# A change to a kernel

A Trainium2 kernel in raw Bass. Each change is traced through the code before it is run; then its result is given, and at the end why.

## The inputs

From the reference program:

~~~python
D_MODEL = 1024
BATCH = 1
SEQ = 512
DEPTH = 2
DEC_BATCH = 8
DEC_SEQ = 8
PAST_LEN = 1024
PAGE_SIZE = 128
N_A_LAYERS = DEPTH // 2
N_B_LAYERS = DEPTH - N_A_LAYERS
RET_HEADS = 4
RET_DK = D_MODEL // RET_HEADS
RET_DV = 2 * D_MODEL // RET_HEADS
RET_CHUNK = 128
NSA_HEADS = 16
NSA_GROUPS = 4
HEADS_PER_GROUP = NSA_HEADS // NSA_GROUPS
HEAD_DIM = D_MODEL // NSA_HEADS
CMP_BLOCK = 32
CMP_STRIDE = 16
CMP_HIDDEN = HEAD_DIM
SEL_BLOCK = 64
N_SELECT = 16
N_LOCAL = 2
WINDOW = 512
Q_BLOCK = 64
D_FF = 2816
ROPE_THETA = 10000.0
EPS = 1e-6
NEG = -1e30
BIG = 1e9
N_ROWS = 4
kernel_name = 'yoco_retnet_nsa_macaron_step'
~~~

The reference program's inputs, by name, type and shape:

~~~text
x_prompt: float32 [1, 512, 1024]
x_sample: float32 [8, 8, 1024]
state_ret: float32 [1, 8, 4, 256, 512]
cache_kv: float32 [80, 128, 4, 4, 64]
cache_win: float32 [8, 512, 2, 4, 64]
page_table: int32 [8, 8]
ffn_norm: float32 [2, 2, 1024]
ffn_w_in: float32 [2, 2, 1024, 5632]
ffn_w_out: float32 [2, 2, 2816, 1024]
ret_norm: float32 [1, 1024]
ret_w_in: float32 [1, 1024, 6144]
ret_w_out: float32 [1, 2048, 1024]
kv_norm: float32 [1024]
kv_w: float32 [1024, 1536]
k_norm: float32 [3, 64]
cmp_w1: float32 [2, 2048, 64]
cmp_b1: float32 [2, 64]
cmp_w2: float32 [2, 64, 64]
cmp_pe: float32 [2, 32, 64]
nsa_norm: float32 [1, 1024]
nsa_w_in: float32 [1, 1024, 1072]
q_norm: float32 [1, 64]
nsa_w_out: float32 [1, 1024, 1024]
~~~

## The kernel

This version passes the check below. Parts that the changes do not touch are left out, as marked.

~~~python
from contextlib import ExitStack
import numpy as np
import concourse.bass as bass
from concourse import mybir
ALU = mybir.AluOpType
ACT = mybir.ActivationFunctionType
AX_X = mybir.AxisListType.X
F32 = mybir.dt.float32
F32R = mybir.dt.float32r
I32 = mybir.dt.int32
ds = bass.ds
P = 128
D = 1024
KT = D // P
PT, SB, SQ = 512, 8, 8
ST = SB * SQ
NT = PT + ST
HALF = NT // 2
FF = 2816
FT = FF // P
FH = FT // 2
RH, DK, DV = 4, 256, 512
# ... lines 23 to 25 left out
PAST, PAGE, NPHYS = 1024, 128, 80
NPG = PAST // PAGE
SEL = 64
NSEL = PAST // SEL
NC_P, NC_S = 31, 63
WIN = 512
# ... lines 32 to 34 left out
UA = KT * P
UB = FH * P
FFN_UNITS, FFN_USES = 2 * (2 * FH + KT), 2 * (FH + KT // 2)
RU, RU0, RU1 = 16, 9, 8
STAGES = ["ffn0", "ret", "ffn1", "kv", "ffn2", "nsa", "ffn3"]
UNITS = {"ret": RH * RU, "kv": 12, "nsa": 18}
USES = {"ret": (RH * RU0, RH * RU1), "kv": (5, 4), "nsa": (8, 8)}
def running(count):
    at, out = 0, {}
# ... lines 44 to 47 left out
U0, _ = running(lambda s: UNITS.get(s, FFN_UNITS))
# ... lines 49 to 51 left out
class Chain:
    def __init__(self, eng, sem):
        self.eng, self.sem, self.base, self.n = eng, sem, 0, 0
    def step(self, ins):
        ins.then_inc(self.sem, 1)
        self.n += 1
    def wait(self):
        self.eng.wait_ge(self.sem, self.base + self.n)
    def link(self, ins):
        self.step(ins)
        self.wait()
# ... lines 63 to 69 left out
def trunk_program(nc, a, o):
    with ExitStack() as ctx:
        def sb(stack, name, shape, dt=F32):
            return stack.enter_context(nc.sbuf_tensor(name, shape, dt))
        def sem(name):
            return ctx.enter_context(nc.semaphore(name))
# ... lines 76 to 81 left out
        ones_v, rot, ident, same = (mats[:, i, :] for i in range(4))
# ... lines 83 to 85 left out
        xf = sb(ctx, "x_normed", [P, 2, NT])
# ... lines 87 to 89 left out
        pgt = sb(ctx, "page_table", [1, SB * NPG], I32)
        rb = sb(ctx, "stats_broadcast", [P, 2, 5, P])
# ... lines 92 to 109 left out
        with kvp:
            k_t = sb(kvp, "k_T", [P, 4, NT])
            v_tok = sb(kvp, "v_tok", [P, 5, 512])
# ... lines 113 to 118 left out
            with ExitStack() as s:
                xh_f, xl_f = sb(s, "xh_f", [P, KT, NT], F32R), sb(s, "xl_f", [P, KT, NT], F32R)
                hh, hl = sb(s, "hh", [P, FH, NT], F32R), sb(s, "hl", [P, FH, NT], F32R)
                sg = sb(s, "silu_gate", [P, NT])
                hf = sb(s, "h_full", [P, NT])
            with ExitStack() as s:
                kraw = sb(s, "kv_raw", [P, 8, NT])
                parts_k = sb(s, "head_parts_k", [P, 4, NT])
                pg0 = sb(s, "cmp_pages_0", [P, NPG, 512])
# ... lines 128 to 131 left out
                with ExitStack() as s2:
                    xh_k = sb(s2, "xh_k", [P, KT, NT], F32R)
                    xl_k = sb(s2, "xl_k", [P, KT, NT], F32R)
                pages_in = [pg0, sb(s, "cmp_pages_1", [P, NPG, 512])]
# ... lines 136 to 140 left out
            with ExitStack() as s:
# ... lines 142 to 144 left out
                kp = sb(s, "k_pages", [P, NPG, 2, PAGE])
                cmask = sb(s, "cmp_mask", [P, 2, 4, NC_P])
                smask = sb(s, "new_key_mask", [P, SB, 64])
                wmask = sb(s, "window_mask", [P, 8])
                iot = sb(s, "block_numbers", [P, 14])
                ovl = sb(s, "overlap", [NC_S, 14])
                vp = sb(s, "v_pages", [P, NPG, 256])
                with ExitStack() as s2:
                    xh_n = sb(s2, "xh_n", [P, KT, NT], F32R)
                    xl_n = sb(s2, "xl_n", [P, KT, NT], F32R)
                    parts_n = sb(s2, "head_parts_n", [P, 4, NT])
                    sel_e = sb(s2, "gate_rows", [ST, SB, P])
                    sel_m = sb(s2, "gate_mask", [P, 48])
                    gw = sb(s2, "gates_by_row", [P, SB, 48])
                ah, al = sb(s, "ah", [P, KT, NT], F32R), sb(s, "al", [P, KT, NT], F32R)
                with ExitStack() as s2:
                    cm_r = sb(s2, "unit_and_causal", [P, 2, P], F32R)
                    pr = sb(s2, "probs", [P, 2, 2, PT])
                    prt = sb(s2, "probs_T", [P, 2, 2, PT])
                    c64 = sb(s2, "cmp_stats", [P, 2, 64])
                    vcr = sb(s2, "vc_by_tile", [P, 256])
                    stat = sb(s2, "att_stats", [P, 2, 2, 2])
                    sums = sb(s2, "att_sums", [P, 4, 2])
                    ls = sb(s2, "att_gates", [P, 2, 2])
                with ExitStack() as s2:
                    kw = sb(s2, "k_window", [P, 2, WIN])
                    vw = sb(s2, "v_window", [P, 4, 256])
# ... lines 172 to 178 stand in the diff
                    sst2 = sb(s2, "sample_stats", [P, 16])
# ... lines 180 to 187 stand in the diff
                    for t in (oh_r, ol_r))
        pm, og = xf, sq[:, :, 0:DV]
        rb_flat = rb.rearrange("p a i d -> p (a i d)")
        ssb = rb_flat[:, 0:5 * P].rearrange("p (c i) -> p c i", c=5)
        qm = rb_flat[:, 5 * P:9 * P].rearrange("p (t b j i) -> p t b j i", t=2, b=2, j=4)
        def padded(t):
            first = rq[:, t, PT:PT + 1]
            return bass.AP(first.tensor, first.offset, [first.ap[0], [2 * SQ, 4], [1, 32]])
        rb_rows = rb.rearrange("p a i d -> p (a i) d")
        pct = [over_resting(atab, P, KT), over_resting(rb_rows, P, KT)]
        pc = prt.rearrange("p a g c -> p (a g c)")
        pc_valid = pc.rearrange("p (b c) -> p b c", c=32)[:, :, 0:NC_P]
        q_flat, v_flat = q.rearrange("p t c -> p (t c)"), v_tok.rearrange("p t c -> p (t c)")
        kps = [kp[:, :, :, :], q_flat[:, 0:NPG * 2 * PAGE].rearrange("p (j g c) -> p j g c", j=NPG, g=2)]
        kps_flat = [kp.rearrange("p j g c -> p j (g c)"),
                    q_flat[:, 0:NPG * 2 * PAGE].rearrange("p (j c) -> p j c", j=NPG)]
        vps = [vp[:, :, :], q_flat[:, 2048:2048 + NPG * 256].rearrange("p (j c) -> p j c", j=NPG)]
        kws = [kw[:, :, :], v_flat[:, 0:2 * WIN].rearrange("p (g c) -> p g c", g=2)]
        vws = [vw[:, :, :], v_flat[:, 1024:2048].rearrange("p (k c) -> p k c", k=4)]
        ps = ctx.enter_context(nc.psum_tensor("ps", [P, 8, 512], F32))
# ... lines 208 to 215 left out
        phase = sem("phase_done")
# ... lines 217 to 224 left out
        consts = [(gain, "gain"), (mats, "mats"), (mcol, "mcol"), (causal, "causal"), (pgt, "pt")]
# ... lines 226 to 228 left out
        def barrier(eng, n):
            eng.drain().then_inc(phase, 1)
            eng.wait_ge(phase, 4 * n)
        def split_high(act, u, slot, size, after=True):
# ... lines 233 to 235 left out
            act.activation(wh[:, slot, 0:size], wf[:, slot, 0:size], ACT.Copy).then_inc(hi_ready, 1)
# ... lines 237 to 240 left out
        def add_squares(dve, ready, n_ready, used, n_used, slot):
# ... lines 242 to 244 left out
            dve.tensor_tensor(r[:, :], r[:, :], sq[:, slot, :], ALU.add).then_inc(used, 1)
# ... lines 246 to 249 left out
        def square(act, m, k, slot, row):
# ... lines 251 to 253 left out
            act.activation(row, x[:, ds(k, 1), :].rearrange("p o c -> p (o c)"), ACT.Square).then_inc(sq_ready, 1)
        def add_square(dve, m, j, slot):
            q_ = roots_before(m)
            first = isinstance(j, int) and j == 1
# ... lines 258 to 263 left out
        def by_token_pe(pe, n, bank=7):
# ... lines 265 to 268 left out
        def by_token_act(act, n, bank=7):
            act.wait_ge(rt_sum, rt_before(n) + 1)
            act.activation(rt[:, 0:4], ps[:, bank, 0:4], ACT.Copy).then_inc(rt_ready, 1)
            act.activation(rt[0:ST, 4:5], ps[0:ST, bank, 4:5], ACT.Copy).then_inc(rt_ready, 1)
# ... lines 273 to 275 left out
        def high(act, xh, g0, k):
            act.activation(xh[:, k, :], x[:, k, :], ACT.Copy, scale=gain[:, g0 + k:g0 + k + 1]).then_inc(xh_ready, 1)
        def norm_act(act, n, m, xh, g0):
# ... lines 279 to 286 left out
            else:
                s = STAGES[m]
                act.wait_ge(w_used, U0[s])
# ... lines 290 to 363 left out
        def ffn_pe(pe, f, s, n, m):
            for h in range(2):
# ... lines 366 to 378 left out
                pe.wait_ge(h_ready, FH * (2 * f + h + 1))
                take_block(pe, ub + 22, 0, f0 + FH)
                for k in range(FH):
                    if k == FH - 1:
                        pe.wait_ge(h_ready, 1 + FH * (2 * f + h + 1))
# ... lines 384 to 388 left out
        def ffn_act(act, ca, f, s, n, m, last):
            stored(act, f)
            norm_act(act, n, m, xh_f, G_FFN + 8 * f)
            for h in range(2):
# ... lines 393 to 399 left out
                def outs(i, more=True):
# ... lines 401 to 404 left out
                    if end:
                        for k in range(1 if last_i else 2):
                            act.wait_ge(free[k], (F0, F1)[k][s] + 15 * h + FH + i + 1)
                            first = isinstance(i, int) and i == k == 0
# ... lines 409 to 419 left out
        def ffn_dve(dve, cv, f, s, n, m, last):
            stored(dve, f)
            norm_dve(dve, cv, n, m, xh_f, xl_f, G_FFN + 8 * f)
            for h in range(2):
                ub, f0, f1 = U0[s] + 30 * h, F0[s] + 15 * h, F1[s] + 15 * h
                def pair(j, size):
                    u = ub + 2 * j
                    dve.wait_ge(w_used, u + 1)
                    if not (isinstance(j, int) and f == h == j == 0):
                        dve.wait_ge(h_ready, 1 + FH * (2 * f + h) + j)
# ... lines 430 to 432 left out
                    dve.wait_ge(sg_ready, FH * (2 * f + h) + j + 1)
# ... lines 434 to 437 left out
                    dve.tensor_tensor(hl[:, ds(j, 1), :], hf[:, :].unsqueeze(1),
                                      hh[:, ds(j, 1), :].bitcast(F32), ALU.subtract).then_inc(h_ready, 1)
# ... lines 440 to 481 left out
        def past(eng, s, n):
            if n > 0:
                eng.wait_ge(s, n)
# ... lines 485 to 488 left out
        def head_pe(pe, h):
            u0, a0, a1 = head_at(h)
            more = h + 1 < RH
# ... lines 492 to 512 left out
            def scores(c):
                b = S_BANK[c]
                c0, m = TILES[c]
                for t in range(2):
                    asks = rq[:, t, c0:c0 + m] if c < 4 else padded(t)
                    pe.matmul(ps[0:m, b, 0:P], rk[:, t, c0:c0 + m], asks, start=(t == 0), stop=(t == 1))
                for t in range(2):
                    mm = pe.transpose(ps[0:m, b, P + P * t:2 * P + P * t], rk[:, t, c0:c0 + m], ident)
                mm.then_inc(s_done, 1)
# ... lines 522 to 618 left out
        def ret_act(act, ca):
            norm_act(act, N_RET, 1, xh_r, G_RET)
            def taken(u, slot, to):
                act.wait_ge(w_used, u + 1)
                act.activation(wide(to), bank2(2 * slot), ACT.Copy).then_inc(free[slot], 1)
# ... lines 624 to 628 left out
        def head_act(act, h, taken):
            u0, a0, a1 = head_at(h)
            more = h + 1 < RH
# ... lines 632 to 638 left out
            act.activation(rv[0:ST, 4, :], ps[0:ST, 0, :], ACT.Copy, scale=rt[0:ST, 4:5]).then_inc(free[0], 1)
            for t in range(4):
                act.activation(rv[:, t, :], ps[:, 4 + t, :], ACT.Copy, scale=rt[:, t:t + 1]).then_inc(v_ready, 1)
            act.wait_ge(v_ready, 4 * h + 4)
            act.activation(rvh[:, :, :], rv[:, 0:4, :], ACT.Copy).then_inc(vh_ready, 1)
# ... lines 644 to 647 left out
            def copied(n, slot):
# ... lines 649 to 651 left out
                act.activation(on[:, slot, :], ps[:, 7, :], ACT.Copy).then_inc(o_copied, 1)
# ... lines 653 to 656 left out
            def high(c):
                act.wait_ge(og_mid, 5 * h + c + 1)
                c0, m = TILES[c]
                act.activation(oh_r[:, :, c0:c0 + m], og[:, c % 2, 0:4 * m].rearrange("p (v m) -> p v m", v=4),
                               ACT.Copy).then_inc(og_high, 1)
# ... lines 662 to 694 left out
        def head_dve(dve, cv, h):
            u0, a0, a1 = head_at(h)
            more = h + 1 < RH
# ... lines 698 to 702 left out
            def scores(n):
                c = ORDER[n]
                b = S_BANK[c]
                dve.wait_ge(s_done, 5 * h + n + 1)
                m = TILES[c][1]
                dec = rdec if c < 4 else rsdec
                cv.step(dve.tensor_tensor(ssb[0:m, c, :], ps[0:m, b, 0:P], dec[:, h, :], ALU.mult))
                keys = ps[0:m, b, P:3 * P]
                if c == 4:
                    for n in range(4):
                        ins = dve.tensor_scalar(km[:, n, :], keys, rcol[0:m, 1 + n, h:h + 1], None, ALU.mult)
                        if n < 3:
                            cv.step(ins)
                    ins.then_inc(sk_ready, 1)
                else:
                    cv.link(dve.tensor_scalar(kth[:, c, :], keys, rcol[:, 0, h:h + 1], None, ALU.mult))
                    dve.scalar_tensor_tensor(ktl[:, c, :], keys, rcol[:, 0, h:h + 1],
                                             kth[:, c, :].bitcast(F32), ALU.mult, ALU.subtract
                                             ).then_inc(sk_ready, 1)
            def carried(c):
# ... lines 723 to 727 left out
                else:
                    dve.wait_ge(o_done, 6 * h + 2 + c)
                    dve.scalar_tensor_tensor(state[:, :, :], state[:, :, :], rcol[:, 5, h:h + 1], two,
                                             ALU.mult, ALU.add).then_inc(st_done, 1)
# ... lines 732 to 765 left out
            def updated(odd, t, bank):
                dve.wait_ge(up_done, 4 * h + 2 * odd + t + 1)
                dve.scalar_tensor_tensor(sst[:, :, t, :], sst[:, :, t, :], rcol[:, 6, h:h + 1],
                                         ps[:, bank:bank + 4, :], ALU.mult, ALU.add).then_inc(up_new, 1)
# ... lines 770 to 811 left out
            dve.tensor_tensor(on[:, 2, :], on[:, 2, :], ps[:, 7, :], ALU.add).then_inc(o_added, 1)
# ... lines 813 to 820 left out
            for i in range(4):
                u = u0 + 10 + 2 * more + i
                for k in range(2):
# ... lines 824 to 830 left out
                    dve.tensor_tensor(t, t, bank2(2 * k), ALU.add).then_inc(free[k], 1)
# ... lines 832 to 903 left out
        def item_sums_pe(pe, j, bank, form=BY_TOKEN):
# ... lines 905 to 910 left out
        def item_spread_pe(pe, j, b0, b1, form=BY_TOKEN):
            pe.wait_ge(hq_wide, j + 1)
            past(pe, hq_out, j)
            for t, (c0, m) in enumerate(form[0]):
                out = ps[:, b0, c0:c0 + m] if c0 < 512 else ps[:, b1, 0:m]
                mm = pe.matmul(out, rb[0:m, j % 2, t, :], ident[0:m, 0:m], start=True, stop=True)
# ... lines 917 to 922 left out
        def item_square_act(act, j, raw, n=NT):
            past(act, hq_sum, j - 1)
            act.activation(sq[:, j % 2, 0:n], raw, ACT.Square).then_inc(hq_sq, 1)
        def item_root_act(act, j, bank, form=BY_TOKEN):
# ... lines 927 to 932 left out
        def item_widen_dve(dve, cv, j):
            dve.wait_ge(hq_root, 2 * j + 2)
            past(dve, hq_spread, j - 1)
            cv.link(dve.reciprocal(st[:, j % 2, :, :], st[:, j % 2, :, :]))
            dve.tensor_copy(rb[:, j % 2, :, :].rearrange("p i (w d) -> p i w d", w=2),
                            st[:, j % 2, :, :].unsqueeze(3).to_broadcast([P, 5, 2, DH])).then_inc(hq_wide, 1)
        def item_normed_dve(dve, cv, j, b0, b1, raw, col, part, form=BY_TOKEN):
            dve.wait_ge(hq_spread, j + 1)
            past(dve, hq_rot, j - 1)
# ... lines 942 to 945 left out
            past(dve, hq_out, j)
        def item_cos_dve(dve, cv, j, part):
            cv.step(dve.tensor_tensor(part[:, 2, :], part[:, j % 2, :], atab[:, 0, :], ALU.mult))
        def item_out_dve(dve, cv, j, b0, b1, part, out):
            dve.wait_ge(hq_rot, j + 1)
            past(dve, hq_out, j)
            for b, cols, at in BY_TOKEN[2]:
                cv.step(dve.tensor_tensor(part[:, 3, cols], ps[:, (b0, b1)[b], at], atab[:, 1, cols], ALU.mult))
            cv.wait()
            dve.tensor_tensor(out, part[:, 2, :], part[:, 3, :], ALU.add).then_inc(hq_out, 1)
            dve.wait_ge(hq_out, j + 1)
        def past_cos_dve(dve, cv, j, part, nc_, n):
# ... lines 958 to 960 left out
            cv.step(dve.tensor_tensor(rows(part[:, 2, 0:n]), rows(part[:, j % 2, 0:n]), table, ALU.mult))
        def past_out_dve(dve, cv, j, bank, part, nc_, n, out):
# ... lines 963 to 965 left out
            past(dve, hq_out, j)
            table = ctab[:, 1, 0:nc_].unsqueeze(1).to_broadcast([P, n // nc_, nc_])
            cv.step(dve.tensor_tensor(rows(part[:, 3, 0:n]), rows(ps[:, bank, 0:n]), table, ALU.mult))
            cv.wait()
            dve.tensor_tensor(out, part[:, 2, 0:n], part[:, 3, 0:n], ALU.add).then_inc(hq_out, 1)
# ... lines 971 to 976 stand in the diff
            sem(n) for n in ("cmp_product", "cmp_next_ready", "cmp_hidden_ready", "cmp_gelu_ready",
                             "kc_product", "vc_product", "kc_raw_ready", "vc_taken"))
        UK, N_KV = U0["kv"], 3
        KV_BARRIER, ATT_BARRIER = 1, 2
# ... lines 981 to 985 left out
        def chunks_of(e):
            return (NC_P, 32) if batch_of(e) is None else (NC_S, 64)
        def kv_pe(pe):
            first_pair_pe(pe, UK, (F0["kv"], F1["kv"]), xh_k, xl_k, 3)
            item_sums_pe(pe, 0, 6)
            for i in range(2, 8):
# ... lines 992 to 995 left out
                unit_pe(pe, UK + i, i % 2, (F0, F1)[i % 2]["kv"] + i // 2, KT, xh_k, xl_k, between)
# ... lines 997 to 1006 left out
                elif i == 5:
                    pe.wait_ge(kv_tabs, 16 * 5)
            pe.wait_ge(free[0], F0["kv"] + 4)
# ... lines 1010 to 1021 left out
                                           start=(k == 0 and n == 0), stop=(k == KT - 1 and n == 2))
                mm.then_inc(w_used, 1)
            barrier(pe, KV_BARRIER)
            def hidden(e):
                b = batch_of(e)
# ... lines 1027 to 1033 stand in the diff
                        if b is None:
                            rhs, ch = xp[:, v, :, t, :], 32
                        else:
                            rhs, ch = pages_in[b % 2][:, :, v * 256:(v + 1) * 256].rearrange(
                                "p j (g t c) -> p t g j c", g=G, t=8)[:, t], 64
                        mm = pe.matmul(ps[:, SLOTS[e % 2][v], 0:G * ch], w1[:, v, t, :], rhs,
                                       start=(t == 0), stop=(t == 7))
                    mm.then_inc(cp_h, 1)
            def out(e):
                nc_, _ = chunks_of(e)
                pe.wait_ge(cp_ge, 2 * e + 2)
                past(pe, ck_ready, e)
                past(pe, vc_taken, e)
# ... lines 1047 to 1073 left out
        def kv_act(act, ca):
            norm_act(act, N_KV, 3, xh_k, G_KV)
            for i in range(8):
                split_high(act, UK + i + 2, i % 2, UA)
                if i < 4:
                    act.wait_ge(free[i % 2], (F0, F1)[i % 2]["kv"] + 1 + i // 2)
# ... lines 1080 to 1083 left out
            act.activation(cb[:, :, 0], ps[DH:P, 4, 1:4:2], ACT.Copy).then_inc(pos_ready, 1)
# ... lines 1085 to 1088 left out
            act.activation(v_tok[0:ST, 4, :], ps[0:ST, 0, :], ACT.Copy, scale=rt[0:ST, 4:5]).then_inc(free[0], 1)
# ... lines 1090 to 1092 left out
            barrier(act, KV_BARRIER)
            def taken(e):
                row = 0 if batch_of(e) is None else batch_of(e) + 1
                n = 2 * chunks_of(e)[0]
                act.wait_ge(cp_kc, e + 1)
                act.activation(ck[:, row, 0:n], ps[:, 2, 0:n], ACT.Copy).then_inc(ck_ready, 1)
            for e in range(N_CMP):
                nc_, ch = chunks_of(e)
                for v in range(2):
                    act.wait_ge(cp_h, 2 * e + v + 1)
# ... lines 1103 to 1121 left out
        def kv_dve(dve, cv):
# ... lines 1123 to 1138 left out
            dve.tensor_tensor(cb[:, :, 1], cb[:, :, 1], gain[0:DH, G_B1:G_B1 + 2], ALU.add
# ... lines 1140 to 1142 left out
            barrier(dve, KV_BARRIER)
            for par in range(2):
                for g in range(2):
                    for v in range(2):
                        src = kraw[g * DH:(g + 1) * DH, 2 * v:2 * v + 2, 0:PT].rearrange(
# ... lines 1148 to 1151 left out
            def taken(e):
                b, (nc_, _) = batch_of(e), chunks_of(e)
                out_v = vc_p[:, :] if b is None else vc_s[:, b, :]
# ... lines 1155 to 1162 left out
            for e in range(N_CMP):
                nc_, ch = chunks_of(e)
                for v in range(2):
                    dve.wait_ge(cp_p1, 2 * e + v + 1)
                    dve.tensor_tensor(
# ... lines 1168 to 1170 left out
                        ALU.add).then_inc(cp_hid, 1)
# ... lines 1172 to 1184 left out
        def kv_pool(pool, cg):
            pool.wait_ge(free[0], F0["kv"])
            pool.wait_ge(free[1], F1["kv"])
            for t, name in ((atab, "atab"), (ctab, "ctab")):
                pool.dma_start(t[:], a[name]).then_inc(kv_tabs, 16)
            for t, name in ((w1, "w1"), (w2, "w2"), (pe_t, "pe")):
                pool.dma_start(t[:], a[name]).then_inc(kv_tabs, 16)
            def batch(b, s, products=None):
# ... lines 1193 to 1199 stand in the diff
            batch(0, 0)
            pool.wait_ge(free[0], F0["kv"] + 4)
            pool.wait_ge(free[1], F1["kv"] + 4)
            pool.dma_start(o["kv_fm"][:, 0:4, :], kraw[:, 0:4, :]).then_inc(kv_sent, 16)
            barrier(pool, KV_BARRIER)
            pool.dma_start(o["kv_fm"][:, 4:8, :], k_t[:, :, :]).then_inc(kv_sent, 16)
            pool.dma_start(o["kv_tok"][:, 0:4, :], v_tok[:, 0:4, :]).then_inc(kv_sent, 16)
            pool.dma_start(o["kv_tok"][0:ST, 4, :], v_tok[0:ST, 4, :]).then_inc(kv_sent, 16)
            batch(1, 1)
# ... lines 1209 to 1214 stand in the diff
        gate_ready, gsel_done, gs_ready = sem("gates_ready"), sem("gate_rows_done"), sem("sample_gates_ready")
        gs_mid, gate_tabs = sem("gates_masked"), sem("gate_tables_in")
        def q_pe(pe):
            first_pair_pe(pe, UN, (F0["nsa"], F1["nsa"]), xh_n, xl_n, 5)
            item_sums_pe(pe, I_Q, 6)
# ... lines 1220 to 1249 left out
            for b in range(SB):
                mm = pe.matmul(ps[:, 2, 48 * b:48 * b + 48], sel_e[:, b, :], gt[0:ST, 4, :],
# ... lines 1252 to 1309 left out
        def past(eng, s, n):
            if n > 0:
                eng.wait_ge(s, n)
        def half(g):
            return slice(DH * g, DH * (g + 1))
        def att_pe(pe):
            def scores(n):
                t, i, j = part(n)
                past(pe, a_exp, n - 1)
                if n == 0:
                    pe.wait_ge(m_ready, 2)
                w = P * (i + 1)
                k = t // 4 + 2 * j
                for g in range(2):
                    pe.matmul(ps[:, 2 * j + g, 0:w], q[half(g), t, i * P:(i + 1) * P], k_t[half(g), k, 0:w],
                              start=True, stop=False, skip_group_check=True)
                for g in range(2):
                    mm = pe.matmul(ps[:, 2 * j + g, i * P:w], cm_r[:, 0, :], cm_r[:, 1, :], start=False,
                                   stop=True, skip_group_check=True)
                mm.then_inc(a_s, 1)
# ... lines 1330 to 1338 left out
            def values(n):
                t, i, j = part(n)
                pe.wait_ge(a_ptv, n + 1)
                pe.wait_ge(a_pta, n + 1)
                if i == j == 0:
                    past(pe, a_o, t - 1)
                def to(g):
                    return ps[half(g), 6 + t % 2, i * P:(i + 1) * P]
                def group(g):
                    return (2 * (t // 4) + g) * DH
                if j == 0:
                    rows = slice(32 * i, 32 * i + 32)
                    for g in range(2):
                        pe.matmul(to(g), vcr[rows, group(g):group(g) + DH], pct[g][rows, t, :], start=True,
                                  stop=False, skip_group_check=True)
                for k in range(i + 1):
                    for g in range(2):
                        c0 = 256 * j + group(g)
                        mm = pe.matmul(to(g), v_tok[:, k, c0:c0 + DH], prt[:, n % 2, g, k * P:(k + 1) * P],
                                       start=False, stop=(j == 1 and k == i), skip_group_check=True)
                mm.then_inc(a_v, 1)
# ... lines 1360 to 1384 left out
        def att_act(act, ca):
            def probs(n):
# ... lines 1387 to 1401 left out
            def high(t):
                act.wait_ge(a_v, 8 * t + 8)
                act.activation(ah[:, t, 0:PT], ps[:, 6 + t % 2, :], ACT.Copy).then_inc(a_high, 1)
            act.activation(cm_r[:, 0, :], ident, ACT.Copy).then_inc(m_ready, 1)
            act.activation(cm_r[:, 1, :], causal[:, :], ACT.Copy).then_inc(m_ready, 1)
            act.wait_ge(c_x, 1)
            act.activation(pc_valid, pc_valid, ACT.Exp, scale=SCALE).then_inc(c_e, 1)
# ... lines 1409 to 1420 left out
        def att_dve(dve, cv):
# ... lines 1422 to 1426 left out
            def scaled(n):
# ... lines 1428 to 1432 left out
                for g in range(2):
                    row = pr[:, j, g, 0:P * (i + 1)]
# ... lines 1435 to 1482 left out
        def att_pool(pool, cg):
# ... lines 1484 to 1486 left out
            for i in range(4):
                ins = pool.tensor_copy(vcr[32 * i:32 * i + NC_P, :], vc_p[:, :])
                if i < 3:
                    cg.link(ins)
# ... lines 1491 to 1497 left out
        N_IN = 16 * (NPG + 1)
        smp_tabs, win_sent, qa_ready, qb_ready = (sem(n) for n in (
            "sample_tables_in", "window_sent", "block_diagonal_ready", "batch_q_ready"))
        (pc_s, pc_x, pc_e, pc_p, pc_t, c_ti, c_tp, c_imp, c_v, c_o) = (sem(f"past_cmp_{n}") for n in (
            "scores", "shifted", "exp", "probs", "turned", "importance_taken", "probs_taken", "importance",
            "values", "o_ready"))
        (b_s, b_mx, b_exp, b_t1, b_t1v, b_t1a, b_v1, b_t2, b_t2v, b_t2a, b_v2, b_o, b_ot) = (
            sem(f"sample_{n}") for n in (
                "scores", "max", "exp", "turned1", "taken1_v", "taken1_a", "values1", "turned2", "taken2_v",
                "taken2_a", "values2", "o_ready", "o_turned"))
        def smp_pe(pe):
# ... lines 1509 to 1520 left out
            for b in range(SB):
                mm = pe.transpose(ps[0:NC_S, 2 + b // 4, b % 4 * P:(b % 4 + 1) * P], pcs[:, b, :], ident)
# ... lines 1523 to 1528 left out
            for b in range(SB):
                for g in range(G):
                    mm = pe.matmul(ps[32 * g:32 * g + 32, 0, b * DH:(b + 1) * DH], prob_t[:, b, 32 * g:32 * g + 32],
                                   vc_s[:, b, g * DH:(g + 1) * DH], start=True, stop=True, tile_position=(0, 32 * g))
            mm.then_inc(c_v, 1)
            pe.wait_ge(c_o, 1)
            def scores(b, s, turn):
                pe.wait_ge(qb_ready, b + 1)
                pe.wait_ge(kin[s], N_IN * (turn + 1))
                pe.nop(nofuse=True)
                for h in range(2):
                    for g in range(2):
                        pe.matmul(ps[64 * g:64 * g + 64, h, :], qb[:, s, g, :], kps[s][:, 4 * h:4 * h + 4, g, :],
                                  start=True, stop=True)
                for g in range(2):
# ... lines 1544 to 1589 stand in the diff
                    batch(2 * bp + s, s, bp)
            batch(SB - 2, 0, SB // 2 - 1)
            batch(SB - 1, 1, SB // 2 - 1, False)
            pe.wait_ge(b_o, 1 + SB)
            for b in range(SB):
# ... lines 1595 to 1620 stand in the diff
            dve.wait_ge(smp_tabs, 16 * 4)
            def over(t, n):
                return t.unsqueeze(2).to_broadcast([P, SB, n])
            dve.wait_ge(pc_s, 1)
            first = ps[:, 5, 0:SB * NC_S].rearrange("p (b c) -> p b c", b=SB)
            cv.link(dve.tensor_reduce(cst[:, 0, :], first, AX_X, ALU.max))
            dve.tensor_tensor(pcs[:, :, :], first, over(cst[:, 0, :], NC_S), ALU.subtract).then_inc(pc_x, 1)
            dve.wait_ge(pc_e, 1)
            cv.link(dve.tensor_reduce(cst[:, 1, :], pcs[:, :, :], AX_X, ALU.add))
# ... lines 1630 to 1639 left out
            cv.link(dve.tensor_reduce(cst[:, 1, :], dtmp[:, 1], AX_X, ALU.max))
            cv.link(dve.tensor_tensor(dtmp[:, 0], numbers, over(cst[:, 1, :], 14), ALU.is_equal))
            cv.link(dve.tensor_scalar(drop[:, :, 1:15], dtmp[:, 0], NEG, None, ALU.mult))
            dve.wait_ge(c_v, 1)
            cv.link(dve.tensor_tensor(oa[:, :, :], ps[:, 0, :].rearrange("p (b c) -> p b c", b=SB), over(gs[:, :, 0], DH),
# ... lines 1645 to 1651 stand in the diff
                past = slc[:, 0:PAST].rearrange("p (s t) -> p s t", s=NSEL)
# ... lines 1653 to 1660 stand in the diff
            def batch(b, more=True):
# ... lines 1662 to 1676 stand in the diff
                dve.scalar_tensor_tensor(to, ps[:, 5, DH:2 * DH], sst2[:, 15:16], to, ALU.mult, ALU.add
                                         ).then_inc(b_o, 1)
            maxima(0)
            cv.loop(SB - 1, 2 + 6 + 1, batch)
            batch(SB - 1, False)
            dve.wait_ge(b_ot, 1)
            for g in range(2):
                cv.step(dve.tensor_copy(
# ... lines 1685 to 1687 left out
            cv.link(dve.tensor_copy(ah[:, :, PT:NT], os_))
            cv.step(dve.tensor_tensor(al[:, :, PT:NT], os_, ah[:, :, PT:NT].bitcast(F32), ALU.subtract))
        def diagonal_pool(pool, cg):
            cg.link(pool.memset(qbd, 0.0))
            for g in range(2):
                rows = slice(g * DH, (g + 1) * DH)
                for t in range(2):
                    ins = pool.tensor_copy(
                        qbd[rows, :, t, 32 * g:32 * g + 32].rearrange("p b (h q) -> p h b q", h=HG),
                        q[rows, t * HG:(t + 1) * HG, PT:NT].rearrange("p h (b q) -> p h b q", b=SB))
                    ins.then_inc(qa_ready, 1)
                pool.wait_ge(qa_ready, 2 * g + 2)
        def values_pool(pool, b, s):
            for j in range(NPG):
                page = pool.value_load(pgt[0:1, ds(b * NPG + j, 1)], min_val=0, max_val=NPHYS - 1)
                pool.dma_start(vps[s][:, j, :], a["pages_v"][ds(page, 1)].rearrange("o p c -> p (o c)")
                               ).then_inc(vin[s], 16)
        def smp_pool(pool):
            def diagonal(b, s):
                pool.tensor_copy(qb[:, s, :, :].rearrange("p t r -> p (t r)"),
                                 qbd[:, ds(b, 1)].rearrange("p o t r -> p (o t r)")).then_inc(qb_ready, 1)
            diagonal(0, 0)
            diagonal(1, 1)
            pool.dma_start(vws[0], a["win_v"][0]).then_inc(vin[0], 16)
            values_pool(pool, 1, 1)
            pool.dma_start(vws[1], a["win_v"][1]).then_inc(vin[1], 16)
            def batch(b, s):
                pool.wait_ge(b_s, 1 + b + 1)
                pool.nop(nofuse=True)
                diagonal(b + 2, s)
                pool.wait_ge(b_v1, b + 1)
                pool.nop(nofuse=True)
                values_pool(pool, b + 2, s)
                pool.wait_ge(b_v2, 1 + b + 1)
                pool.nop(nofuse=True)
                pool.dma_start(vws[s], a["win_v"][ds(b + 2, 1)].rearrange("o p g c -> p (o g) c")
                               ).then_inc(vin[s], 16)
            with pool.Fori(0, SB // 2 - 1) as bp:
                for s in range(2):
                    batch(2 * bp + s, s)
        def smp_sp(sp):
            def pages(b, s):
                for j in range(NPG):
                    page = sp.value_load(pgt[0:1, ds(b * NPG + j, 1)], min_val=0, max_val=NPHYS - 1)
                    sp.dma_start(kps_flat[s][:, j], a["pages_k"][ds(page, 1)].rearrange("o p c -> p (o c)")
                                 ).then_inc(kin[s], 16)
            sp.wait_ge(phase, 4 * ATT_BARRIER)
            pages(0, 0)
            sp.wait_ge(phase, 4 * (ATT_BARRIER + 1))
            for s in range(2):
                if s:
                    pages(1, 1)
                sp.dma_start(kws[s], a["win_k"][s]).then_inc(kin[s], 16)
            with sp.Fori(1, SB // 2) as bp:
                for s in range(2):
                    sp.wait_ge(b_s, 2 * bp + s)
                    sp.nop(nofuse=True)
                    pages(2 * bp + s, s)
                    sp.dma_start(kws[s], a["win_k"][ds(2 * bp + s, 1)].rearrange("o p g c -> p (o g) c")
# ... lines 1747 to 1770 left out
        def nsa_dve(dve, cv):
# ... lines 1772 to 1778 left out
            for i in range(8):
# ... lines 1780 to 1783 left out
                dve.tensor_tensor(t, t, bank2(2 * (i % 2)), ALU.add).then_inc(free[i % 2], 1)
                if i < 7:
                    split_low(dve, UN + 12 + i, i % 2, UA)
        def nsa_pool(pool, cg):
# ... lines 1788 to 1790 left out
            pool.dma_start(sel_m[:], a["sel_m"]).then_inc(gate_tabs, 16)
            pool.dma_start(cmask[:], a["cmask"]).then_inc(att_in, 16)
            for t, name in ((smask, "smask"), (wmask, "wmask"), (iot, "iot"), (ovl, "ovl")):
                pool.dma_start(t[:], a[name]).then_inc(smp_tabs, 16)
            barrier(pool, ATT_BARRIER)
            att_pool(pool, cg)
            diagonal_pool(pool, cg)
            barrier(pool, ATT_BARRIER + 1)
            smp_pool(pool)
            barrier(pool, ATT_BARRIER + 2)
        ROOTS = {"ffn0": 0, "ret": 1, "ffn1": 2, "kv": 3, "ffn2": None, "nsa": 4, "ffn3": 5}
        NORMS = {s: i for i, s in enumerate(STAGES)}
        @block.sync
        def _(sp):
            for i in range(KT // 2):
                sp.dma_start(x[:, 2 * i:2 * i + 2, :], a["x"][:, 2 * i:2 * i + 2, :]).then_inc(x_in[i], 16)
            def load(u, slot, src, size):
                if not (isinstance(u, int) and u < 2):
                    sp.wait_ge(lo_ready, u - 1)
                sp.dma_start(wf[:, slot, 0:size], src).then_inc(landed[slot], 16)
            def load_run(u0, first, count, src, size):
                def two(i, j):
                    for k in range(2):
                        load(u0 + 2 * i + k, k, src[ds(first + 2 * i + k, 1)].rearrange("o p c -> p (o c)"),
                             size)
                start = 0
                if u0 == 0:
                    two(0, 0)
                    start = 1
                with sp.Fori(start, count // 2) as i:
                    two(i, 0)
            ia = ib = 0
# ... lines 1823 to 1831 stand in the diff
                    load_run(U0[s] + 14, ia + 14, 4, a["wa"], UA)
                    ia += UNITS[s]
                else:
                    load_run(U0[s], ia, UNITS[s], a["wa"], UA)
                    ia += UNITS[s]
            for i in range(KT // 2):
                for k in range(2):
                    sp.wait_ge(free[k], (F0_END, F1_END)[k] - KT // 2 + 1 + i)
                    sp.dma_start(o["y"][:, 2 * i + k, :], x[:, 2 * i + k, :]).then_inc(out_done, 16)
            sp.wait_ge(out_done, 16 * KT)
        @block.tensor
        def _(pe):
            pe.wait_ge(consts_in, 16 * N_CONST)
            for s in STAGES:
# ... lines 1846 to 1849 left out
                if s == "kv":
# ... lines 1851 to 1854 left out
        def _(act):
# ... lines 1856 to 1858 left out
            for s in STAGES:
# ... lines 1860 to 1863 left out
                if s == "kv":
# ... lines 1865 to 1868 left out
        def _(dve):
# ... lines 1870 to 1875 left out
            for s in STAGES:
# ... lines 1877 to 1880 left out
                if s == "kv":
# ... lines 1882 to 1885 left out
        def _(pool):
            cg = Chain(pool, chain_g)
            for t, name in consts:
                pool.dma_start(t[:], a[name]).then_inc(consts_in, 16)
            for counted in (h_ready, b_s, b_o, b_v2, b_t2, b_t2v, b_t2a):
                pool.nop(nofuse=True).then_inc(counted, 1)
# ... lines 1892 to 1902 left out
def constants():
# ... lines 1904 to 1911 left out
    row = np.arange(P)
    same = ((row[:, None] // 32 == row[None] // 32) & (row[:, None] % SQ == row[None] % SQ)).astype(f)
# ... lines 1914 to 1935 left out
    at, real = row % 32 % SQ, row % 32 < 2 * SQ
    batch = 2 * (row // 32) + row % 32 // SQ
# ... lines 1938 to 1976 left out
def layouts(v):
# ... lines 1978 to 2000 left out
    kv = [blocks(np.concatenate([kw[:, i] for i in (2, 4, 0, 1)], 1)),
# ... lines 2002 to 2008 left out
    two = [np.concatenate([n, n])[:, None] for n in (*v["k_norm"], v["q_norm"][0])]
# ... lines 2010 to 2043 left out
def assemble(res):
# ... lines 2045 to 2048 left out
    win = np.stack([fm[:, 3], tok[:, 1]], 1)
# ... lines 2050 to 2056 left out
~~~

## The check

Each version is built for the chip and then run in the instruction-level simulator with its race detector on. The run must end, and the outputs must be finite and agree with the reference within bounds. A version can fail by a data race, a semaphore race, a deadlock, NaN or inf, wrong values, a read of memory that it has not written, or a refusal by the build. The simulator fills memory that was never written with NaN and refuses most reads of bytes that still belong to an earlier tile.

## Change 1, to the kernel above

~~~diff
--- before.py
+++ after.py
@@ -172,7 +172,6 @@
                     ps_ = sb(s2, "sample_probs", [P, 1088 + 576])
                     qb = sb(s2, "q_of_batch", [P, 2, 2, 64])
                     pcs = sb(s2, "past_probs_cmp", [P, SB, NC_S])
-                    new_t = sb(s2, "new_probs_T", [ST, 2, P])
                     drop = sb(s2, "dropped_block", [P, SB, NSEL])
                     dtmp = sb(s2, "block_choice", [P, 2, SB, 14])
                     cst = sb(s2, "past_cmp_stats", [P, 3, SB])
@@ -180,8 +179,9 @@
                     oa = sb(s2, "sample_o", [P, SB, DH])
         def over_resting(t, rows, k):
             return t.rearrange("p a c -> p (a c)")[0:rows, 0:k * P].rearrange("p (k c) -> p k c", k=k)
+        pst_w = over_resting(xf, P, 4)
         imp_t, prob_t = over_resting(xf, NC_S, SB), over_resting(sq, NC_S, SB)
-        pst = over_resting(rb.rearrange("p a i d -> p (a i) d"), P, 8)
+        pst = over_resting(rb.rearrange("p a i d -> p (a i) d"), P, 9)
         qbd = over_resting(atab, P, SB).rearrange("p b (t r) -> p b t r", t=2)
         os_ = r[:, 0:KT * ST].rearrange("p (t c) -> p t c", t=KT)
         rvh, rvl = (t.rearrange("p a c -> p (a c)")[:, 0:NCH * DV].rearrange("p (k c) -> p k c", k=NCH)
@@ -971,6 +971,7 @@
             dve.wait_ge(hq_out, j + 1)
         kv_tabs, kvv_ready, kv_sent = sem("kv_tables_in"), sem("kv_v_ready"), sem("kv_rows_sent")
         pin = [sem("cmp_pages_in_0"), sem("cmp_pages_in_1")]
+        pin_sp = [sem("cmp_pages_in_0_sp"), sem("cmp_pages_in_1_sp")]
         pos_ready = sem("cmp_position_part")
         bias_done, bias_ready, xp_ready = sem("cmp_bias_product"), sem("cmp_bias_ready"), sem("cmp_prompt_ready")
         cp_h, cp_p1, cp_hid, cp_ge, cp_kc, cp_vc, ck_ready, vc_taken = (
@@ -1027,7 +1028,10 @@
                 if b is None:
                     pe.wait_ge(xp_ready, 8)
                 else:
-                    pe.wait_ge(pin[b % 2], 16 * NPG * (b // 2 + 1))
+                    half = 8 * NPG
+                    pe.wait_ge(pin[b % 2], half * (b // 2 + 1) + (0 if b % 2 else half))
+                    if b:
+                        past(pe, pin_sp[b % 2], half * (b // 2 + b % 2))
                 past(pe, cp_hid, 2 * (e - 1))
                 for v in range(2):
                     for t in range(8):
@@ -1193,7 +1197,7 @@
                 if products is not None:
                     pool.wait_ge(cp_h, products)
                     pool.nop(nofuse=True)
-                for j in range(NPG):
+                for j in range(NPG if products is None and s == 0 else NPG // 2):
                     page = pool.value_load(pgt[0:1, ds(b * NPG + j, 1)], min_val=0, max_val=NPHYS - 1)
                     pool.dma_start(pages_in[s][:, j, :], a["pages_cmp"][ds(page, 1)].rearrange("o p c -> p (o c)")
                                    ).then_inc(pin[s], 16)
@@ -1209,6 +1213,22 @@
             batch(2, 0, 2)
             batch(3, 1, 6)
             with pool.Fori(2, SB // 2) as bp:
+                for s in range(2):
+                    batch(2 * bp + s, s, 4 * bp + 2 * s)
+        def kv_sp(sp):
+            def batch(b, s, products=None):
+                if products is not None:
+                    sp.wait_ge(cp_h, products)
+                    sp.nop(nofuse=True)
+                for j in range(NPG // 2, NPG):
+                    page = sp.value_load(pgt[0:1, ds(b * NPG + j, 1)], min_val=0, max_val=NPHYS - 1)
+                    sp.dma_start(pages_in[s][:, j, :], a["pages_cmp"][ds(page, 1)].rearrange("o p c -> p (o c)")
+                                 ).then_inc(pin_sp[s], 16)
+            sp.wait_ge(phase, 4 * KV_BARRIER)
+            batch(1, 1)
+            batch(2, 0, 2)
+            batch(3, 1, 6)
+            with sp.Fori(2, SB // 2) as bp:
                 for s in range(2):
                     batch(2 * bp + s, s, 4 * bp + 2 * s)
         UN, N_Q, I_Q = U0["nsa"], 4, 7
@@ -1544,46 +1564,45 @@
                     pe.matmul(ps[64 * g:64 * g + 64, 2, 0:ST], qb[:, s, g, :], k_t[:, g, PT:NT],
                               start=True, stop=True)
                 for g in range(2):
-                    pe.matmul(ps[64 * g:64 * g + 64, 3, :], qb[:, s, g, :], kws[s][:, g, :], start=True, stop=True)
+                    pe.matmul(ps[64 * g:64 * g + 64, 2, 448:512], qb[:, s, g, :], k_t[:, 2 + g, PT:NT],
+                              start=True, stop=True)
                 for g in range(2):
-                    mm = pe.matmul(ps[64 * g:64 * g + 64, 4, 0:ST], qb[:, s, g, :], k_t[:, 2 + g, PT:NT],
-                                   start=True, stop=True)
+                    mm = pe.matmul(ps[64 * g:64 * g + 64, 3, :], qb[:, s, g, :], kws[s][:, g, :], start=True, stop=True)
                 mm.then_inc(b_s, 1)
-            def values(n, probs, keys, first, last):
+            def values(n, probs, keys, first, last, row=0):
                 for g in range(G):
                     mm = pe.matmul(ps[32 * g:32 * g + 32, 5, n * DH:(n + 1) * DH], probs[:, 32 * g:32 * g + 32],
                                    keys[:, g * DH:(g + 1) * DH], start=first, stop=last, skip_group_check=True,
-                                   tile_position=(0, 32 * g))
+                                   tile_position=(row, 32 * g))
                 return mm
             def batch(b, s, turn, more=True):
                 pe.wait_ge(b_exp, b + 1)
-                pe.wait_ge(b_t2v, 1 + 2 * b)
+                if more:
+                    scores(b + 1, 1 - s, turn + s)
                 pe.wait_ge(b_t2a, 1 + b)
                 for k in range(8):
                     mm = pe.transpose(ps[:, 6 + k // 4, k % 4 * P:(k % 4 + 1) * P], ps_[:, k * P:(k + 1) * P],
                                       ident)
                 mm.then_inc(b_t1, 1)
-                if more:
-                    scores(b + 1, 1 - s, turn + s)
+                pe.wait_ge(b_o, 1 + b)
+                pe.transpose(ps[:, 5, P:2 * P], ps_[:, 8 * P:9 * P], ident)
+                pe.wait_ge(b_t2v, 1 + b)
+                for k in range(4):
+                    mm = pe.transpose(ps[:, 4, k * P:(k + 1) * P], ps_[:, (9 + k) * P:(10 + k) * P], ident)
+                mm.then_inc(b_t2, 1)
                 pe.wait_ge(vin[s], N_IN * (turn + 1))
-                pe.wait_ge(b_t1v, b + 1)
                 pe.wait_ge(b_t1a, b + 1)
-                pe.wait_ge(b_o, 1 + b)
+                pe.wait_ge(b_t2a, 1 + b + 1)
                 pe.nop(nofuse=True)
                 for k in range(8):
                     mm = values(0, pst[:, k, :], vps[s][:, k, :], k == 0, False)
                 mm.then_inc(b_v1, 1)
+                values(0, pst[0:ST, 8, :], v_tok[0:ST, 4, 0:256], False, True)
+                pe.wait_ge(b_t2v, 1 + b + 1)
+                pe.nop(nofuse=True)
                 for k in range(4):
-                    pe.transpose(ps[:, 6, k * P:(k + 1) * P], ps_[:, 1088 + k * P:1088 + (k + 1) * P], ident)
-                pe.transpose(ps[0:ST, 7, 0:P], ps_[:, 1024:1088], ident)
-                pe.transpose(ps[0:ST, 7, P:2 * P], ps_[:, 1600:1664], ident).then_inc(b_t2, 1)
-                pe.wait_ge(b_t2v, 1 + 2 * b + 2)
-                pe.wait_ge(b_t2a, 1 + b + 1)
-                pe.nop(nofuse=True)
-                values(0, new_t[:, 0, :], v_tok[0:ST, 4, 0:256], False, True)
-                for k in range(4):
-                    values(1, pst[:, k, :], vws[s][:, k, :], k == 0, False)
-                values(1, new_t[:, 1, :], v_tok[0:ST, 4, 256:512], False, True).then_inc(b_v2, 1)
+                    values(1, pst_w[:, k, :], vws[s][:, k, :], k == 0, False)
+                values(1, pst[ST:P, 8, :], v_tok[ST:P, 4, 256:512], False, True, ST).then_inc(b_v2, 1)
             scores(0, 0, 0)
             with pe.Fori(0, SB // 2 - 1) as bp:
                 for s in range(2):
@@ -1595,26 +1614,30 @@
                 mm = pe.transpose(ps[0:DH, b // 4, b % 4 * P:(b % 4 + 1) * P], oa[:, b, :], ident)
             mm.then_inc(b_ot, 1)
         def smp_act(act):
+            act.activation(v_tok[ST:P, 4, 256:512], v_tok[0:ST, 4, 256:512], ACT.Copy)
             act.wait_ge(pc_x, 1)
             act.activation(pcs[:, :, :], pcs[:, :, :], ACT.Exp, scale=SCALE).then_inc(pc_e, 1)
             act.wait_ge(pc_t, 2)
             act.activation(prob_t, ps[0:NC_S, 2:4, :].rearrange("p k (b r) -> p (k b) r", b=4), ACT.Copy
                            ).then_inc(c_tp, 1)
-            def batch(b):
+            def exps(b):
                 act.wait_ge(b_mx, b + 1)
-                act.wait_ge(b_t2, 1 + b)
                 act.activation(ps_[:, 0:1088], ps[:, 0:3, :].rearrange("p b c -> p (b c)")[:, 0:1088], ACT.Exp,
                                bias=sst2[:, 6:7], scale=SCALE, accum_out=sst2[:, 8:9])
-                act.activation(ps_[:, 1088:1664], ps[:, 3:5, :].rearrange("p b c -> p (b c)")[:, 0:576], ACT.Exp,
+                act.activation(ps_[:, 1088:1664], ps[:, 2:4, :].rearrange("p b c -> p (b c)")[:, 448:1024], ACT.Exp,
                                bias=sst2[:, 7:8], scale=SCALE, accum_out=sst2[:, 9:10]).then_inc(b_exp, 1)
+            def copies(b):
                 act.wait_ge(b_t1, b + 1)
-                act.activation(pst[:, 4:8, :], ps[:, 7, :].rearrange("p (k c) -> p k c", k=4), ACT.Copy
+                act.wait_ge(b_v2, 1 + b)
+                act.activation(pst[:, 0:8, :], ps[:, 6:8, :].rearrange("p b (k c) -> p (b k) c", k=4), ACT.Copy
                                ).then_inc(b_t1a, 1)
                 act.wait_ge(b_t2, 1 + b + 1)
-                act.activation(new_t[:, :, :], ps[0:ST, 7, 0:2 * P].rearrange("p (k c) -> p k c", k=2), ACT.Copy
-                               ).then_inc(b_t2a, 1)
-            with act.Fori(0, SB) as b:
-                batch(b)
+                act.activation(pst[:, 8, :], ps[:, 5, P:2 * P], ACT.Copy).then_inc(b_t2a, 1)
+            exps(0)
+            with act.Fori(0, SB - 1) as b:
+                copies(b)
+                exps(b + 1)
+            copies(SB - 1)
         def smp_dve(dve, cv):
             dve.memset(drop[:, :, :], 0.0).then_inc(drop_set, 1)
             dve.wait_ge(drop_set, 1)
@@ -1645,7 +1668,7 @@
                                       ALU.mult))
             dve.drain().then_inc(c_o, 1)
             slc = ps[:, 0:3, :].rearrange("p b c -> p (b c)")
-            win = ps[:, 3:5, :].rearrange("p b c -> p (b c)")
+            win = ps[:, 2:4, :].rearrange("p b c -> p (b c)")[:, 448:1024]
             def maxima(b):
                 dve.wait_ge(b_s, 1 + b + 1)
                 new = flat(smask[:, ds(b, 1), :])
@@ -1653,8 +1676,8 @@
                 cv.step(dve.tensor_tensor(
                     past, past, flat(drop[:, ds(b, 1), :]).unsqueeze(2).to_broadcast([P, NSEL, SEL]), ALU.add))
                 cv.step(dve.tensor_tensor(slc[:, 1024:1088], slc[:, 1024:1088], new, ALU.add))
-                cv.step(dve.tensor_tensor(win[:, 512:576], win[:, 512:576], new, ALU.add))
-                cv.link(dve.tensor_tensor(win[:, 0:SQ], win[:, 0:SQ], wmask[:, :], ALU.add))
+                cv.step(dve.tensor_tensor(win[:, 0:64], win[:, 0:64], new, ALU.add))
+                cv.link(dve.tensor_tensor(win[:, 64:64 + SQ], win[:, 64:64 + SQ], wmask[:, :], ALU.add))
                 cv.step(dve.tensor_reduce(sst2[:, 5:6], win[:, 0:576], AX_X, ALU.max))
                 cv.link(dve.tensor_reduce(sst2[:, 4:5], slc[:, 0:1088], AX_X, ALU.max))
                 dve.tensor_scalar(sst2[:, 6:8], sst2[:, 4:6], -SCALE, None, ALU.mult).then_inc(b_mx, 1)
@@ -1662,15 +1685,10 @@
                 dve.wait_ge(b_exp, b + 1)
                 cv.link(dve.reciprocal(sst2[:, 12:14], sst2[:, 8:10]))
                 cv.link(dve.tensor_tensor(sst2[:, 14:16], sst2[:, 12:14], flat(gs[:, ds(b, 1), 1:3]), ALU.mult))
-                dve.wait_ge(b_t1, b + 1)
-                dve.tensor_copy(pst[:, 0:4, :], ps[:, 6, :].rearrange("p (k c) -> p k c", k=4)).then_inc(b_t1v, 1)
                 if more:
                     maxima(b + 1)
                 dve.wait_ge(b_t2, 1 + b + 1)
-                for k in range(2):
-                    dve.tensor_copy(pst[:, 2 * k:2 * k + 2, :],
-                                    ps[:, 6, 256 * k:256 * k + 256].rearrange("p (k c) -> p k c", k=2)
-                                    ).then_inc(b_t2v, 1)
+                dve.tensor_copy(pst_w, ps[:, 4, :].rearrange("p (k c) -> p k c", k=4)).then_inc(b_t2v, 1)
                 dve.wait_ge(b_v2, 1 + b + 1)
                 to = flat(oa[:, ds(b, 1), :])
                 cv.link(dve.scalar_tensor_tensor(to, ps[:, 5, 0:DH], sst2[:, 14:15], to, ALU.mult, ALU.add))
@@ -1823,9 +1841,14 @@
             for s in STAGES:
                 if s.startswith("ffn"):
                     for h in range(2):
-                        load_run(U0[s] + 30 * h, ia, 2 * FH, a["wa"], UA)
+                        ahead = 2 if s == "ffn2" and h == 0 else 0
+                        load_run(U0[s] + 30 * h + ahead, ia + ahead, 2 * FH - ahead, a["wa"], UA)
                         load_run(U0[s] + 30 * h + 2 * FH, ib, KT, a["wb"], UB)
                         ia, ib = ia + 2 * FH, ib + KT
+                elif s == "kv":
+                    load_run(U0[s], ia, UNITS[s] + 2, a["wa"], UA)
+                    kv_sp(sp)
+                    ia += UNITS[s]
                 elif s == "nsa":
                     load_run(U0[s], ia, 14, a["wa"], UA)
                     smp_sp(sp)
~~~

### Trace

1. The hunks in order.
 - `new_t` goes from SBUF.
 - `pst_w` is added over `xf` (4 blocks), and `pst` over `rb` grows from 8 to 9 blocks.
 - `pin_sp` adds two semaphores.
 - `hidden` gets new page wait counts.
 - Pool loads half the pages, and a new `kv_sp` loads the rest.
 - `scores` moves the window from banks 3-4 to 2-3, with the new window keys at bank 2, 448:512.
 - `values` takes a row.
 - PE `batch` is reordered, with transposes into banks 6/7, 5 (128:256) and 4.
 - `smp_act` copies V rows to partitions 64:128 and splits into `exps`/`copies`.
 - `smp_dve` gets a new `win` view and one copy to `pst_w`.
 - SP loads two ffn2 units early.

2. Overlays. `rb` is [128, 2, 5, 128], 1280 columns per partition, and 9*128 = 1152 fits. `xf` has 2*NT = 1152 columns, and `pst_w` takes 512. Does `pst_w` collide with `imp_t`, which uses 1024 columns of the same `xf`? `imp_t` feeds the importance product, whose result decides `drop`. DVE builds `drop` before `maxima(0)` and writes `pst_w` only in `batch(0)`, so program order and those waits close it. `pct[1]` on `rb` belongs to attention, before barrier ATT_BARRIER + 1.

3. Page counts, NPG = 8, `half` = 64. Pool posts 8*16 = 128 to `pin[0]` for b=0, then 64 each for b=2, 4, 6: totals 128, 192, 256, 320. The wait is 64*(b//2+1)+64, giving the same four. `pin[1]`: totals 64, 128, 192, 256 against 64*(b//2+1), equal. `pin_sp[0]`: b=2, 4, 6 give 64, 128, 192; the wait 64*(b//2) matches. `pin_sp[1]`: b=1..7 gives 64..256; the wait 64*(b//2+1) matches. b=0 is skipped by `if b:`. No wait can be filled by a later batch's increments, because each later batch on the slot waits on `cp_h`, which PE raises only after the full earlier count.

4. SP page writes. `pages_in[1]` lies where `xh_k`/`xl_k` were, and SP holds at `sp.wait_ge(phase, 4 * KV_BARRIER)`, so all four engines have drained. `batch(2,0,2)` overwrites `pg0` pages 4-7 after `cp_h` >= 2, that is after the first evaluation. The loop waits 4bp+2s run 8, 10, 12, 14 for b = 4..7, the same as Pool's. Pool writes j 0..3 and SP j 4..7, which are disjoint. `pgt` was in before PE's first work (`consts_in`), and the phase wait carries that to SP. The local `half` shadows the function `half(g)` only inside `hidden`, whose printed lines never call it.

5. Can SP's stop at the barrier starve a load? The kv run is now 14 units: 12 plus ffn2's 0 and 1. Unit UK+13 waits `lo_ready` >= UK+12, all twelve kv units split. PE must consume all twelve before its kv barrier, so that count arrives without SP. ffn2 then starts at U0+2, source `ia`+2, count 20; wb still begins at U0+22. Indices and slot parity hold. Unit U0+2 is late until `kv_sp` ends, whose last wait is `cp_h` >= 14; the page products need no ffn2 weights.

6. Score layout. `slc` 0:1088 covers banks 0, 1 and bank 2 columns 0:64. `win` is bank 2 448:512 then bank 3: new keys at 0:64, window at 64:576. The masks moved to `win[:, 0:64]` and `win[:, 64:64 + SQ]`. The second start=True in bank 2 clears bits, not data, by the Trainium skill's PSUM page, and the 0:64 group is already complete. `b_s` hangs on the last matmul.

7. Probability layout. `ps_` columns: past 0:1024, new selected 1024:1088, new window 1088:1152, window 1152:1664. Block 8 transposed gives new selected on partitions 0:63 and new window on 64:127. Blocks 9..12 are the window's four. `pst[0:ST, 8]` meets `v_tok[0:ST, 4, 0:256]`; `pst[ST:P, 8]` meets `v_tok[ST:P, 4, 256:512]`. Row position 64 equals the operands' start partition, which the tensor page requires.

8. Who writes `v_tok[ST:P, 4, 256:512]`? The first ACT copy in `smp_act`, with no increment of its own. `kws[1]`/`vws[1]` use `v_flat` 0:2048, while row 4 is 2048:2560, so no DMA overwrites it. PE reads it after `b_exp`, raised by a later ACT instruction. ScalarE is strict FIFO and its engine-attached increments fire on completion; the first exp of each batch relies on the same carry to the second's `b_exp`. Source rows 0:63 were written in kv, before barriers.

9. Bank and buffer hazards, trips b = 0, 3, 7.
 - Banks 0-3: `scores(b+1)` follows `b_exp` >= b+1, so both exps and `maxima(b)` are past. For b=3, scores(4) waits `b_exp` >= 4.
 - Banks 6/7: rewritten after `b_t2a` >= 1+b (initial 1, one per batch), hence after ACT's copy of b-1.
 - Bank 5: the transpose waits `b_o` >= 1+b, and values wait `b_t2a` >= 2+b, so ACT has left. The values' first start=True clears the bits; group 0 ends before group 1 starts.
 - Bank 4: `b_t2v` now gains one per batch; waits 1+b and 2+b match 1, 2, ..., 9.
 - `pst`: ACT waits `b_v2` >= 1+b, so values(b-1) ended. `pst_w`: DVE's batch b-1 already waited `b_v2`.
 - `ps_`: `exps(b+1)` follows `copies(b)`, which waits `b_t2` >= 2+b, after all 13 transposes. That replaces the removed wait.
 - `sst2[:, 8:10]`: DVE's reciprocal is linked before `b_mx`.

10. Row tiles: two TensorE writes from different row tiles in one bank and quadrant can collide. In bank 5 the row-0 K=64 matmuls and the row-64 ones are separated by sixteen K=128 matmuls that occupy all rows, and the following writes are full-row transposes. No pair of disjoint row tiles stands adjacent there.

11. Deadlock, batch b. PE needs `b_exp`(b), which needs `maxima(b)`, which DVE runs in b-1 after scores(b), issued at the head of PE's b-1. PE then gives `b_t1`; DVE's b-1 end gives `b_o`; PE gives `b_t2`; ACT gives `b_t1a` and `b_t2a`; DVE gives `b_t2v` after `maxima(b+1)`, whose scores are already out. `b_v1`/`b_v2` release Pool. For b=7 `more` is False and `copies(SB - 1)` closes ACT. The chain count 2+6+1 still holds, since the removed DVE copies were not chain steps.

12. Semaphores grow by two; the full total stands partly in left-out lines, so it stays a small unknown against the 256 on the core, of which some are reserved. SBUF shrinks.

13. Weighing: no fault was found. The riskiest new access is PE's read of `v_tok[ST:P, 4, 256:512]`, closed by the FIFO carry to `b_exp`; next is SP's early weight load, closed by `lo_ready` reaching UK+12 before the barrier. The forecast is a pass.

Verdict before the run: it passes the check (chance of passing: 83 in 100).

### Result

The version failed with a data race.

~~~text
PsumBankConflict: PSUM bank conflict (core 0): PE WRITE(ps) and the earlier PE WRITE(ps) both use PSUM bank 5, partitions 0-31, and nothing orders them: the earlier instruction is PE instruction #15337 and engine PE is only synchronized with PE instructions through #15304. PSUM collision: two Tensor Engine matmuls from different row tiles (stationary operands at SBUF partitions 0 and 64, tiling mode 64x32) write the same PSUM bank quadrant (partitions 0-31 and 0-31) without ordering. The PE array runs different row tiles of one tiling mode concurrently; on trn2 this is NRT error 1004 (PSUM_COLLISION) at 4 or more fp32 columns per matmul and silently wrong sums at 1-2 columns.
Prior Instruction I-11419 :  PE Matmult out=[dt.float32@ps_set+2560:[[4096, 32], [1, 64]]] in=[dt.float32@v_tok_set+2048:[[2560, 64], [1, 64]], dt.float32@stats_broadcast_set+1024:[[1280, 64], [1, 32]]] start_tensor_calc=False stop_tensor_calc=True tile_size=(64, 32) tile_position=(0, 0) 
Current Instruction I-11441 :  PE Matmult out=[dt.float32@ps_set+2624:[[4096, 32], [1, 64]]] in=[dt.float32@v_tok_set+166144:[[2560, 64], [1, 64]], dt.float32@stats_broadcast_set+82944:[[1280, 64], [1, 32]]] start_tensor_calc=False stop_tensor_calc=True tile_size=(64, 32) tile_position=(64, 0) 
~~~

## Trying a fix

Both writers are in `values`. The earlier is the new-selected product, `pst[0:ST, 8, :]`, group 0, row 0; the current one is the new-window product with `ST` as row: 166144 = 64*2560 + 2304 and 82944 = 64*1280 + 1024. Both write bank 5, partitions 0-31. From #15304, the last PE work observed through `b_t2v`, 32 past products lead to #15337, and nothing later waits on it. Step 10 counted the sixteen K=128 window products between as separation, but their program distance is no completion wait. The change's row-64 form, replacing `new_t`, set this off. A repair can make PE wait for all four row-0 products. Moving `b_v1` onto the last keeps one increment per batch. The opposite crossing already passes through `b_v2`, then `b_o`.

~~~diff
--- before.py
+++ after.py
@@ -1597,6 +1597,6 @@
                 for k in range(8):
                     mm = values(0, pst[:, k, :], vps[s][:, k, :], k == 0, False)
-                mm.then_inc(b_v1, 1)
-                values(0, pst[0:ST, 8, :], v_tok[0:ST, 4, 0:256], False, True)
+                values(0, pst[0:ST, 8, :], v_tok[0:ST, 4, 0:256], False, True).then_inc(b_v1, 1)
+                pe.wait_ge(b_v1, b + 1)
                 pe.wait_ge(b_t2v, 1 + b + 1)
                 pe.nop(nofuse=True)
~~~

`b_v1` reaches b+1 only when the last row-0 product of batch b completes, and PE waits for it before any row-64 product. Pool's existing `b_v1` count stays right and its release only moves later. PE waits on work already issued, so no cycle of waits arises. The remaining risk is a second fault first reached by the row-64 product, chiefly its read of the ACT-copied `v_tok` rows, ordered through `b_exp`. A pass is more likely. Chance of passing: 82 in 100.

The patched version passed the check.

The pass confirms that waiting for the last row-0 product closes the reported conflict, though not on a chip, where the version was not run. The fault is cured, with one increment of `b_v1` per batch kept. The patch orders more than the row-64 write alone needs: the sixteen window products also wait for the row-0 products, and Pool is released after those products instead of before them. "nothing later waits on it" is false: `b_v2`, then `b_o`, covers #15337 after the row-64 products.

## Why change 1 failed

The Trainium skill's PSUM page gives the rule, from AWS: different row tiles may not access one PSUM bank at the same time, and software must synchronize them. Before the change, `new_t` held both new-key operands on partitions 0:63, so every product in `values` started at row 0 and queue order sufficed. Whether the full-height matmuls between would keep the two apart on a chip is unclear.

The trace in hindsight. Step 10 found the right bank and the right two row tiles, then closed with "separated by sixteen K=128 matmuls that occupy all rows" and "No pair of disjoint row tiles stands adjacent there". Distance in the queue was taken for ordering, where the rule asks for synchronization by software.

The printed code showed the gap. The only wait between the two calls is on `b_t2v`, and DVE raises it after `dve.wait_ge(b_t2, 1 + b + 1)`. PE increments `b_t2` on the last bank 4 transpose, ahead of `values(0, pst[0:ST, 8, :], ...)`. Step 9 counted the waits on `b_t2v` for the reuse of bank 4, and did not ask whether they cover the row-0 products in bank 5.

Step 7 was right that row position 64 is legal for the operands; legality did not settle the shared bank. The page counts in step 3 and the cycle check in step 11 hold on a recount, and the patched version, with one more wait on PE, ran to the end.

To carry over. When a change gives matmuls a second row position in a PSUM bank and quadrant that another row tile writes, find a wait whose increment follows the earlier write's completion, or keep the two row tiles in different banks; a wait on an older increment, or full-height matmuls in between, did not satisfy this check.
